# A change to a kernel

A Trainium2 kernel in raw Bass. Each change is traced through the code before it is run; then its result is given, and at the end why.

## The inputs

From the reference program:

~~~python
D_MODEL = 1024
BATCH = 1
SEQ = 256
DEPTH = 1
HEAD_DIM = 64
NSA_HEADS = 8
NSA_KV_GROUPS = 2
NSA_HPG = NSA_HEADS // NSA_KV_GROUPS
NSA_WIDTH = NSA_HEADS * HEAD_DIM
NSA_KV_WIDTH = NSA_KV_GROUPS * HEAD_DIM
CMP_LEN = 32
CMP_STRIDE = 16
CMP_HIDDEN = 2 * HEAD_DIM
SLC_BLOCK = 64
SLC_TOPN = 16
WINDOW = 512
MOBA_HEADS = 8
MOBA_WIDTH = MOBA_HEADS * HEAD_DIM
MOBA_BLOCK = 256
MOBA_TOPK = 3
TOTAL_HEADS = NSA_HEADS + MOBA_HEADS
Q_CHUNK = 32
RMS_EPS = 1e-6
COL_WIDTHS = (NSA_WIDTH, 6 * NSA_KV_WIDTH, 3 * NSA_HEADS, NSA_WIDTH, 3 * MOBA_WIDTH, MOBA_WIDTH, 2 * D_MODEL)
IN_COLS = NSA_WIDTH + 6 * NSA_KV_WIDTH + 3 * NSA_HEADS + NSA_WIDTH + 3 * MOBA_WIDTH + MOBA_WIDTH + 2 * D_MODEL
GRID_W = 64
CTX_LEN = 256
H_A = 8
KV_A = 2
G_A = H_A // KV_A
DH_A = 64
WINDOW_2 = 128
BLOCK = 128
BAND = BLOCK + 2 * WINDOW_2
H_B = 8
NOPE_B = 64
ROPE_B = 32
V_B = 64
Q_RANK = 384
KV_RANK = 256
MLA_SCALE = (NOPE_B + ROPE_B) ** -0.5
W_QA = H_A * DH_A
W_KA = KV_A * DH_A
def setup_inputs(seed=0):
    out = dict(first_inputs(seed))
    for name, value in second_inputs(seed + 1).items():
        if name != "x":
            out[name + "_2"] = value
    return out
def setup_inputs(seed=0):
    import zlib
    import numpy as np
    out = dict(_drawn_inputs(seed))
    spreads = {}
    factors = {'cmp_pe_k': 8.0,
     'ctx_2': 4.127,
     'b_mod_2': 8.0,
     'norm_attn_2': 8.0,
     'norm_ffn_2': 8.0,
     'sink_2': 8.0,
     'q_norm_2': 8.0,
     'kv_norm_2': 8.0,
     'w_q_up_2': 4.202}
    for name, (base, spread) in spreads.items():
        noise = np.random.default_rng([zlib.crc32(name.encode()), seed]).standard_normal(out[name].shape)
        drawn = base * np.exp(spread * noise) if base else spread * noise
        out[name] = __import__('jax').numpy.asarray(drawn.astype(out[name].dtype))
    for name, factor in factors.items():
        out[name] = (out[name] * factor).astype(out[name].dtype)
    return out
~~~

## The kernel

This version passes the check below. Parts that the changes do not touch are left out, as marked.

~~~python
from contextlib import ExitStack
import numpy as np
import concourse.bass as bass
from concourse import mybir
F32 = mybir.dt.float32
F32R = mybir.dt.float32r
ALU = mybir.AluOpType
ACT = mybir.ActivationFunctionType
AX_X = mybir.AxisListType.X
P = 128
S = 256
TOK = S // P
D = 1024
KC = D // P
HD = 64
EPS = 1e-6
FAR = 1e30
# ... lines 18 to 21 left out
CMPW = 16
# ... lines 23 to 29 left out
MLA_SCALE = float(QK) ** -0.5
E = 16
CAP = 32
CHOSEN = 64
# ... lines 34 to 40 stand in the diff
WARM = {"slT": 2, "cuT": 5}
# ... lines 42 to 48 stand in the diff
        i = n - N_DENSE
        if i in (3, 9):
            return 10 if i == 3 else 9
# ... lines 52 to 58 stand in the diff
WIDTH = {"W2": 280, "X2": 416}
DENSE = ["xT00", "xT01", "xT10", "xT11", "rB", "qa0", "qa1", "kvc", "kvs", "va0", "va1", "qb0", "qb1",
         "kb0", "cH", "kb1", "cT", "vb0", "cK", "vb1", "cS", "za0", "za1", "cP", "zb0", "zb1",
         "cO0", "cO1", "gA00", "gA10", "yaT0", "gA01", "yaT1", "gA11", "modT0", "wa00", "ybT0",
# ... lines 63 to 75 stand in the diff
GROUPS = [name for name in DENSE + TAIL if name not in ROUTER]
BANK_OF = {name: n % 2 for n, name in enumerate(GROUPS)} | ROUTER
# ... lines 78 to 88 stand in the diff
            "X0": "xa10", "QU": "qu10", "KU1": "xkv11", "OUT0": "ou10", "OUT1": "ou11"}
NSA, WIN, MOBA = range(3)
UNITS = [(NSA, j) for j in range(4)] + [(WIN, j) for j in range(4)] + [(MOBA, j) for j in range(4)]
ROUND_AFTER = {name: r for r, name in enumerate(
    ["qb0", "qb1", "kb0", "kb1", "vb0", "vb1", "za0", "za1", "zb0", "zb1", "gA00", "gA10", "gA01", "gA11"])}
SPLIT_AT = {"WO0": {"wb01": (2, 0), "mT01": (0, 1), "mT11": (0, 1)}, "WO1": {"wo10": (3, 1)}, "X2": {"clT": (0, 4)}}
def schedule():
    out = []
    for name in DENSE:
# ... lines 98 to 100 left out
        def quarters(when):
            for sl, at in SPLIT_AT.items():
                for _ in range(at.get(name, (0, 0))[when]):
                    k = SPLIT.index(sl)
                    out.append(("split", (k, sum(i == ("split", (k, q)) for i in out for q in range(4)))))
        quarters(0)
        out.append(("dense", name))
        quarters(1)
        if name == "rB":
            out += [("split", (0, q)) for q in range(4)]
        if name == "xkv10":
            out += [("pair", 0), ("mask", 0), ("mask", 1), ("soften", 0), ("soften", 1)]
# ... lines 113 to 118 stand in the diff
            out.append(("mod kept", KEPT_AFTER[name]))
        for k in VEC_AFTER.get(name, []):
            out.append(("vec", k))
        if name in ROUND_AFTER:
            r = ROUND_AFTER[name]
            if r < len(UNITS):
                out.append(("score", r))
            if 0 <= r - 1 < len(UNITS):
                out.append(("turn", r - 1))
            if 0 <= r - 2:
                out.append(("pv", r - 2))
        if name == "cO1":
            out.append(("ya", 0))
        if name == "gA11":
            out.append(("yb", 0))
        if name == "wa11":
            out.append(("context", 0))
# ... lines 136 to 139 left out
def build(nc, A, out):
    ctx = ExitStack()
    with ctx:
        def sem(name):
            return ctx.enter_context(nc.semaphore(name))
# ... lines 145 to 154 left out
        x_sb = sb("x_sb", TOK * D)
# ... lines 156 to 158 left out
        rows = sb("rows", TOK * D)
        tabs = sb("tabs", 4096)
        mo = sb("mo", 4096)
        qk = sb("qk", 5120)
# ... lines 163 to 174 left out
        def view(tensor, start, cols, pattern=None, **sizes):
            v = tensor[:, start:start + cols]
            return v.rearrange(pattern, **sizes) if pattern else v
        def tiny(cols):
            a = used.get("small", 0)
            used["small"] = a + cols
            assert a + cols <= 1600
            return small[:, a:a + cols]
        def slot(name):
            b = BUFFER[STREAM.index(name)]
            if b < 2:
                return ring[:, b * SLOT:(b + 1) * SLOT]
            if b < 4:
                return parts[:, (b - 2) * SLOT:(b - 1) * SLOT]
            return {4: qk, 5: tabs, 6: mo, 7: vvc}[b][:, 0:SLOT]
# ... lines 190 to 199 left out
        def thirds(name):
            first = 2 * TURN[STREAM.index(name)] - 2
# ... lines 202 to 302 left out
        mod = view(modr, 0, 512)
        csil_row = view(modr, 512, 1024)
        bias = [view(tabs, 3072, 512), view(lat, 1024, 512)]
# ... lines 306 to 310 left out
        ohT = view(qk, 4096, 1024, "p (g s) -> p g s", g=NG)
# ... lines 312 to 315 left out
        gcol = tiny(KC)
        nat = tiny(KC)
        nff = tiny(KC)
        nfc = tiny(KC)
        modc = tiny(96)
        mc = modc.rearrange("p (v q) -> p v q", v=2)
        qn = tiny(3)
        kvn = tiny(2)
        sink = tiny(8)
        iota = tiny(CAP)
        wr = tiny(KC * 32).rearrange("p (c e) -> p c e", c=KC)
        fold = tiny(E)
        cc = tiny(2 * KC)
        ccE = tiny(2 * KC)
        csil = tiny(KC * 32).rearrange("p (c v) -> p c v", c=KC)
        gates = tiny(48).rearrange("p (t i) -> p t i", t=TOK)
        ss = tiny(16)
        rs = tiny(16)
        half = tiny(4)
        mx = tiny(8).rearrange("p (u i) -> p u i", u=2)
        nm = tiny(8).rearrange("p (u i) -> p u i", u=2)
        sums = tiny(48).rearrange("p (u i) -> p u i", u=12)
        rc = tiny(48).rearrange("p (u i) -> p u i", u=12)
        cst = tiny(48).rearrange("p (i n) -> p i n", i=3)
        mx2 = tiny(32)
        nm2 = tiny(32)
        sm2 = tiny(32)
        sk2 = tiny(32)
        rc2 = tiny(32)
        scl = tiny(4 * KC).rearrange("p (i c) -> p i c", i=4)
        aff = tiny(32).rearrange("p (t e) -> p t e", t=TOK)
        rst = tiny(8)
# ... lines 348 to 354 stand in the diff
        top8 = tiny(8)
        chose = tiny(2 * E)
        tri = tiny(P + 1)
        partial = view(modr, 1024, 256, "p (t s) -> p t s", t=TOK)
        bank = [ctx.enter_context(nc.psum_tensor(f"bank{i}", [P, 512], F32)) for i in range(8)]
        DB = [bank[i] for i in (0, 1, 3, 4, 5, 6, 7, 2)]
        MB = bank[2]
# ... lines 362 to 364 left out
        OB = (VB, MB)
# ... lines 366 to 374 left out
        mod_used = sem("mod_used")
# ... lines 376 to 414 left out
        mod_kept = sem("mod_kept")
        cond_row_out = sem("cond_row_out")
        cond_row_in = sem("cond_row_in")
        vec_in = [sem(f"vec_in{i}") for i in range(4)]
# ... lines 419 to 424 stand in the diff
        masked = sem("masked")
        maxed = sem("maxed")
        exps = sem("exps")
# ... lines 428 to 485 left out
        def filled(eng, name):
            eng.wait_ge(d_ready[BANK_OF[name]], USE_OF[name])
        def kept(eng, name):
            eng.wait_ge(d_free[BANK_OF[name]], USE_OF[name])
# ... lines 490 to 505 left out
        def released(eng, name):
# ... lines 507 to 510 left out
            elif name[0] == "M":
                eng.wait_ge(mod_used, int(name[1:]) + 1)
# ... lines 513 to 546 left out
        def _(eng):
            stream = A["stream"]
            for t in range(TOK):
                eng.dma_start(xn[:, t, :], A["x"][t * P:(t + 1) * P, :]).then_inc(x_in[t], 16)
            def load_piece(name, j):
                n = STREAM.index(name)
                pieces = slot_pieces(name)
                at = sum(piece.shape[1] for piece in pieces[:j])
                where = third_in[thirds(name)[j] % 3] if BUFFER[n] == 8 else slot_in[BUFFER[n]]
                eng.dma_start(pieces[j], stream[n, :, at:at + pieces[j].shape[1]]).then_inc(where, 16)
            def early_slots():
# ... lines 558 to 577 left out
                eng.dma_start(slot("D0.0")[:, 0:SLOT // 2], stream[n, :, 0:SLOT // 2]).then_inc(out_half_in, 16)
                filled(eng, "ou11")
                eng.dma_start(slot("D0.0")[:, SLOT // 2:], stream[n, :, SLOT // 2:]).then_inc(slot_in[3], 16)
# ... lines 581 to 588 left out
                n = STREAM.index(REUSED)
                eng.dma_start(x_sb[:, 512:2048], stream[n, :, 0:1536]).then_inc(side_in, 16)
            for n, name in enumerate(STREAM[:-4]):
# ... lines 592 to 597 left out
                if before:
# ... lines 599 to 601 left out
                    if name == "G1.0":
                        eng.wait_ge(half_used, 2)
                        eng.dma_start(slot(name)[:, 0:SLOT // 2], stream[n, :, 0:SLOT // 2]).then_inc(half_in[1], 16)
                    released(eng, STREAM[before[-1]])
                    if name == "X0":
                        filled(eng, LAST_USE["X2"])
# ... lines 608 to 613 left out
                elif name == "G1.0":
                    eng.dma_start(slot(name)[:, SLOT // 2:], stream[n, :, SLOT // 2:]).then_inc(slot_in[b], 16)
                elif name == "W0":
                    for h in range(2):
                        a = SLOT // 2 * h
                        eng.dma_start(slot(name)[:, a:a + SLOT // 2], stream[n, :, a:a + SLOT // 2])\
# ... lines 620 to 625 left out
                if name == "W1":
                    for dst, x in constants:
                        eng.dma_start(dst, A[x]).then_inc(const_in, 16)
                    eng.dma_start(sink, A["sink"].to_broadcast([P, 8])).then_inc(const_in, 16)
                if name == "W4":
                    released(eng, "W2")
                    eng.dma_start(tabs[:, 0:8 * CAUSAL], A["nsa_table"]).then_inc(nsa_table_in, 16)
                    for i in range(2):
                        eng.dma_start(bias[i], A["mod_bias"][:, 512 * i:512 * i + 512]).then_inc(bias_in[i], 16)
                if name == "W5":
                    eng.wait_ge(cond_ready, 1)
                    eng.dma_start(cond_row.rearrange("o (p c) -> p (o c)", p=P), csil_col).then_inc(cond_row_out, 16)
                if name == "M1":
                    eng.wait_ge(cond_row_out, 16)
# ... lines 640 to 649 stand in the diff
                    kept(eng, "cO1")
                    eng.dma_start(cn, A["ctx"].rearrange("(t p) d -> p t d", p=P)).then_inc(ctx_in, 16)
                    eng.dma_start(post, A["norm_post"].to_broadcast([P, D])).then_inc(post_in, 16)
                for k in VEC_LOADS.get(name, []):
# ... lines 654 to 657 left out
                    eng.dma_start(vec_at[k % 4], A["vecs"][k]).then_inc(vec_in[k % 4], 16)
            for h in range(2):
                for i in range(4):
                    name = f"D{NG - 1}.{i}"
                    n = STREAM.index(name)
                    if h == 0:
                        released(eng, STREAM[max(k for k in range(n) if BUFFER[k] == BUFFER[n])])
                    a, b = SLOT // 2 * h, SLOT // 2 * h + SLOT // 2
                    if name == STREAM[-1] and h == 1:
# ... lines 667 to 676 left out
        def _(eng):
            act = nc.scalar
            steps = [0]
            def own(ins):
                steps[0] += 1
                ins.then_inc(act_step, 1)
                eng.wait_ge(act_step, steps[0])
            eng.dma_start(gcol, A["norm_pre"]).then_inc(gain_in, 16)
            eng.dma_start(ident[:, :], A["ident"]).then_inc(early_in, 16)
# ... lines 686 to 696 left out
            for t in range(TOK):
                eng.wait_ge(x_in[t], 16)
                sum_squares(xn[:, t, :], t, pt[:, 0:D])
            def turned_mod(name, dst, add, mult):
                filled(eng, name)
                t = int(name[-2])
                for c in range(4):
                    k = 4 + c
                    ins = act.activation(dst[:, k, t * P:(t + 1) * P], D_(name)[:, c * P:(c + 1) * P], ACT.Identity,
                                         bias=add[:, k:k + 1], scale=mult[:, k:k + 1])
                leave(ins, name)
            def soften(u):
                eng.wait_ge(u_neg, u + 1)
                if u < 16:
# ... lines 711 to 714 left out
                    act.activation(sk2[:, u:u + 1], sink[:, h:h + 1], ACT.Exp, bias=nm2[:, u:u + 1]).then_inc(u_sink, 1)
# ... lines 716 to 719 left out
            for kind, n in SCHEDULE:
                if kind == "split":
# ... lines 722 to 725 left out
                    if name == "X2":
                        eng.wait_ge(split_v, 4 * SPLIT.index("WO1") + 4)
# ... lines 728 to 730 left out
                    copy(quarter(high, name, q), quarter(slot(name), name, q)).then_inc(split_a, 1)
# ... lines 732 to 748 left out
                elif kind == "dense":
# ... lines 750 to 791 left out
                    elif name == "cT":
# ... lines 793 to 810 left out
                    elif name in ("cxT01", "cxT11"):
                        turned_mod(name, hcT, mc[:, 1, 0:8], scl[:, 1, :])
                    elif name in ("hT01", "hT11"):
                        turned_mod(name, hfull, mc[:, 0, 0:8], scl[:, 0, :])
                        t = int(name[2])
                        if t == 0:
                            eng.wait_ge(x1_ready, 2)
                            sum_squares(xn[:, 1, :], 9, sp[:, 0:D])
# ... lines 819 to 829 left out
                    elif name[:2] == "wo":
# ... lines 831 to 833 left out
                        if h == 1:
                            kept(eng, f"wo{t}0")
                            kept(eng, name)
                            sum_squares(rn[:, t, :], 4 + t, sp[:, 0:D])
                            if t == 0:
                                eng.wait_ge(x1_ready, 1)
                                sum_squares(xn[:, 0, :], 8, sp[:, 0:D])
                    elif name[:2] == "xa":
                        filled(eng, name)
# ... lines 843 to 850 stand in the diff
                        if h == 1:
                            kept(eng, name)
                            kept(eng, f"xa{t}2")
# ... lines 854 to 897 left out
            def chosen(src, g):
                for c in range(4):
                    ins = act.activation(xs[:, c, :], src[:, c * P:(c + 1) * P], ACT.Identity,
                                         bias=mc[:, 0, 24 + c:25 + c], scale=scl[:, 2, c:c + 1])
                return ins
            def soft(t):
                eng.wait_ge(logit_max, t + 1)
                act.activation(aff[:, t, :], logit[:, t, :], ACT.Exp, bias=rst[:, t:t + 1],
# ... lines 906 to 911 left out
            for name in TAIL:
# ... lines 913 to 929 left out
                elif name[:2] == "gx" and int(name[2]) % 2:
                    filled(eng, name)
                    c = int(name[2])
                    leave(act.activation(xs[:, c, :], D_(name)[:, 0:P], ACT.Identity,
                                         bias=mc[:, 0, 24 + c:25 + c], scale=scl[:, 2, c:c + 1]), name)
# ... lines 935 to 958 left out
        def _(eng):
# ... lines 960 to 962 left out
            pool.memset(qk[:, 1024:2048], 0.0).then_inc(cleared, 1)
            pool.memset(csil, 0.0)
# ... lines 965 to 968 left out
            for n, (k, w) in enumerate([(0, 1), (1, 1), (2, 2), (6, 2), (4, 1), (8, 1), (5, 1), (9, 1), (10, 2), (12, 2),
# ... lines 970 to 982 left out
                pool.tensor_tensor(rs[:, k:k + w], ss[:, k:k + w], half[:, 2:3].to_broadcast([P, w]), ALU.pow)\
                    .then_inc(roots, 1)
                if n == 1:
# ... lines 986 to 994 stand in the diff
            def begin(name):
                if USE_OF[name] >= 2:
                    eng.wait_ge(d_free[BANK_OF[name]], USE_OF[name] - 1)
                return D_(name)
            def turn(dst, src, n=P, m=P):
                return pe_.transpose(dst, src, ident[0:n, 0:n])
# ... lines 1001 to 1005 left out
            def product(o, lhs, rhs, chunks):
                for c in range(chunks):
                    ins = pe_.matmul(o, lhs(c), rhs(c), start=(c == 0), stop=(c == chunks - 1))
                return ins
            def parts_product(name, outs_, lhs, rhs, chunks, quarter=0, last=False):
                k = SPLIT.index(name)
                for i, o in enumerate(outs_):
                    for c in range(chunks):
                        if not last and i == 0 and c % 2 == 0:
                            eng.wait_ge(split_v, 4 * k + quarter + c // 2 + 1)
                        for n, (a, b) in enumerate(((0, 0), (0, 1), (1, 0))):
                            ins = pe_.matmul(o, lhs(a, c, i), rhs(b, c, i), start=(c == 0 and n == 0),
                                             stop=(c == chunks - 1 and n == 2))
                        if last and i == len(outs_) - 1 and c % 2 == 1 and c < chunks - 1:
# ... lines 1020 to 1023 left out
            def turned_products(name, sl, col, last):
                w, u = split_weights, (uhigh, xlow)
                return parts_product(sl, [D_(name)[:, 0:S], D_(name)[:, S:2 * S]],
                                     lambda a, c, i: w[a][:, c, col + P * i:col + P * i + P], lambda b, c, i: u[b][:, c, :],
                                     KC, 0, last)
            def split_rows(name, sl, t, low, last, width=512):
                w, u = x2_weights if sl == "X2" else split_weights, (uhigh, low)
                return parts_product(sl, [D_(name)[:, 0:width]], lambda a, c, i: u[a][:, c, t * P:(t + 1) * P],
                                     lambda b, c, i: w[b][:, c, 0:width], KC, 0, last)
            def rows_product(name, w, col, width, t, src, dst=0, chunks=KC):
                return product(D_(name)[:, dst:dst + width], lambda c: src[:, c, t * P:(t + 1) * P],
                               lambda c: w[:, c, col:col + width], chunks)
# ... lines 1036 to 1040 left out
            def weights(name, chunks, width):
                return slot(name)[:, 0:chunks * width].rearrange("p (c n) -> p c n", c=chunks)
            def done(ins, name):
                ins.then_inc(d_ready[BANK_OF[name]], 1)
            def first_queries(name, half_):
                w = weights("W0", KC, 512)
                for i in range(2):
                    col = 256 * int(name[2]) + P * i
                    for c in range(4 * half_, 4 * half_ + 4):
                        ins = pe_.matmul(D_(name)[:, S * i:S * i + S], w[:, c, col:col + P], u32[:, c, :],
                                         start=(c == 0 and i == 0), stop=(c == KC - 1 and i == 1))
                return ins
            def spread_roots():
                eng.wait_ge(roots, TOK)
                begin("rB")
                for t in range(TOK):
                    ins = pe_.matmul(D_("rB")[:, t * P:(t + 1) * P], rs[:, t:t + 1].to_broadcast([P, P]), ident[:, :],
                                     start=True, stop=True)
                done(ins, "rB")
            def unread(n, o=TB[0]):
# ... lines 1061 to 1067 stand in the diff
                    a = 32 * (c % 4)
                    ins = pe_.matmul(D_(name)[a:a + 32, 0:1], wr[:, c, :], mc[:, 0, 24 + c:25 + c], start=(c < 4),
                                     stop=(c >= 4), tile_position=(0, a))
                done(ins, name)
            def dense(name):
                if name == "lgb":
                    shift_sums(name)
                elif name[:2] == "xT":
                    t, h = int(name[2]), int(name[3])
                    if name == "xT00":
                        eng.wait_ge(cleared, 1)
                        for _ in range(8):
                            pe_.matmul(TB[0][:, 0:P], qk[:, 1024:1152], qk[:, 1152:1280], start=True, stop=True)
# ... lines 1081 to 1086 left out
                elif name == "rB":
# ... lines 1088 to 1098 left out
                elif name in ("qa0", "qa1", "qb0", "qb1", "kb0", "kb1"):
# ... lines 1100 to 1112 left out
                elif name[:2] in ("va", "vb", "za", "zb", "gA", "gB"):
                    t = int(name[2])
                    sl = {"va": "W2", "vb": "W5", "za": "W6", "zb": "W7", "gA": "W8", "gB": "W10"}[name[:2]]
                    if name[:2] in ("gA", "gB") and name[3] == "1":
                        sl = {"gA": "W9", "gB": "W11"}[name[:2]]
                    begin(name)
                    done(split_rows(name, sl, t, xlow, t == 1, WIDTH.get(sl, 512)), name)
                elif name == "cH":
# ... lines 1121 to 1123 left out
                    w = slot("WC").rearrange("p (i l e) -> p i l e", i=2, l=LP)
# ... lines 1125 to 1184 left out
                elif name[:4] == "modT":
                    r = int(name[4])
                    eng.wait_ge(mod_kept, r + 1)
# ... lines 1188 to 1198 left out
                elif name in ("ck0", "ck1", "cc0", "cc1"):
# ... lines 1200 to 1205 left out
                    width = 256 if name[1] == "k" else 288
# ... lines 1207 to 1238 left out
                elif name[:2] == "hT":
                    t, h = int(name[2]), int(name[3])
                    eng.wait_ge(normed, 5 + t)
                    if name == "hT00":
                        eng.wait_ge(outs, len(UNITS))
                    turn_tiles(name, rn[:, t, 512 * h:512 * h + 512])
                elif name[:2] == "xa":
# ... lines 1246 to 1250 left out
                    done(split_rows(name, sl, t, hlow, t == 1, WIDTH.get(sl, 512)), name)
# ... lines 1252 to 1269 left out
                elif name[:2] == "qu":
                    t, h = int(name[2]), int(name[3])
                    if name == "qu01":
                        arrived(eng, "QU")
# ... lines 1274 to 1276 left out
                    w = weights("QU", 3, 768)
# ... lines 1278 to 1295 left out
            def mod_slot(n):
                arrived(eng, f"M{n}")
                if n == 0:
# ... lines 1299 to 1309 stand in the diff
                kind, j = UNITS[u]
                q = qbT if kind == MOBA else qaT
                k = {NSA: ksw[:, 0, :], WIN: ksw[:, 1, :], MOBA: kbT[:, j, :]}[kind]
                return q[:, j, :], k
            def scores_free(s):
                if s == 1:
                    eng.wait_ge(u_masked, 2)
                if s == 2:
                    for x in [x for x in DENSE if x not in ROUTER][-2:]:
# ... lines 1319 to 1323 left out
            def window_scores(s):
# ... lines 1325 to 1329 left out
                for b in range(2):
                    j, _, q = unit_of(2 * s)
                    h = slice(HD * b, HD * b + HD)
                    pe_.matmul(score_bank(2 * s + b)[:, :], qwT[h, j, q * P:(q + 1) * P], kwin[h, :], start=True, stop=True,
                               tile_position=(HD * b, 0)).then_inc(u_scores, 1)
            for kind, n in SCHEDULE:
# ... lines 1336 to 1342 left out
                elif kind == "mod":
                    mod_slot(n)
                elif kind == "score":
# ... lines 1346 to 1350 left out
                    if n == 8:
                        for x in ("qb0", "qb1", "kb0", "kb1"):
# ... lines 1353 to 1355 left out
                    for t, a, w in ((1, P, S), (0, 0, P)):
                        for b in range(2):
                            h = slice(HD * b, HD * b + HD)
                            ins = pe_.matmul(SB[b][:, a:a + w], q[h, t * P:(t + 1) * P], k[h, 0:w], start=True, stop=True,
# ... lines 1360 to 1421 left out
            def pair_pv(p, tiles):
                if 0 in tiles:
# ... lines 1424 to 1427 left out
                    else:
                        if p == 0:
                            kept(eng, "kr")
                        else:
                            eng.wait_ge(mod_kept, 2)
# ... lines 1433 to 1711 left out
        def _(eng):
# ... lines 1713 to 1715 left out
            def own(ins):
                steps[0] += 1
                ins.then_inc(dve_step, 1)
                eng.wait_ge(dve_step, steps[0])
            def mean_begun(k, w, width, n_squares):
                eng.wait_ge(squares, n_squares)
                dve.tensor_scalar(ss[:, k:k + w], ss[:, k:k + w], 1.0 / width, EPS, ALU.mult, ALU.add).then_inc(means, 1)
# ... lines 1723 to 1807 left out
            def unit_out(u):
                kind, j = UNITS[u]
                eng.wait_ge(pvs, u + 1)
                own(dve.reciprocal(rc[:, u, :], sums[:, u, :]))
                if kind != MOBA:
                    i = 8 * (kind + 1) + j
                    own(dve.tensor_tensor(rc[:, u, :].rearrange("p (b q) -> p b q", b=2),
# ... lines 1815 to 1855 left out
            def unit_scale(u):
                eng.wait_ge(u_recip, u + 1)
                dve.tensor_scalar(soft_at[u % 4], soft_at[u % 4], rc2[:, u:u + 1], None, ALU.mult).then_inc(u_norm, 1)
# ... lines 1859 to 1864 stand in the diff
                eng.wait_ge(vec_in[k % 4], 16 * (k // 4 + 1))
                dve.tensor_tensor_reduce(vec_at[k % 4], vec_at[k % 4], csil_row, 1.0, 0.0, ALU.mult, ALU.add,
                                         mc[:, 0, 32 + k:33 + k]).then_inc(vec_used, 1)
# ... lines 1868 to 1874 stand in the diff
                if kind == "split":
                    n, q = n
                    name = SPLIT[n]
                    eng.wait_ge(split_a, 4 * n + q + 1)
                    high, low = x2_parts if name == "X2" else (weight_parts, weight_parts[:, SLOT:])
                    dve.tensor_tensor(quarter(low, name, q), quarter(slot(name), name, q),
# ... lines 1881 to 1891 left out
                    if u >= 2:
                        eng.wait_ge(pvs, u - 1)
                    dve.tensor_copy(ptn[:, u % 2, 1, :], TB[1][:, 0:CAUSAL]).then_inc(turned_b, 1)
# ... lines 1895 to 1903 stand in the diff
                    eng.wait_ge(outs, 8)
                    kept(eng, "cO1")
                    dve.tensor_tensor(mo[:, 2048:3072], mo[:, 2048:3072], zz[:, 0:1024], ALU.mult).then_inc(ya_ready, 1)
# ... lines 1907 to 1909 left out
                elif kind == "context":
                    eng.wait_ge(ctx_in, 16)
                    for t in range(TOK):
                        own(dve.tensor_tensor_reduce(sp[:, 0:D], cn[:, t, :], cn[:, t, :], 1.0, 0.0, ALU.mult,
                                                     ALU.add, ss[:, 2 + t:3 + t]))
                    mean_root(2, 2, D, 2)
# ... lines 1916 to 1918 left out
                elif kind == "dense":
                    name = n
                    if name[:2] == "xT":
# ... lines 1922 to 1928 left out
                        if h == 1:
                            mean_begun(t, 1, D, t + 1)
                    elif name == "rB":
# ... lines 1932 to 1960 left out
                    elif name == "va1":
                        kept(eng, name)
                        own(dve.tensor_scalar(gates, gates, 0.5, 0.5, ALU.mult, ALU.add))
# ... lines 1964 to 2163 left out
            def softened(t):
                name = ("ls0", "lg1")[t]
                filled(eng, name)
                if t == 0:
                    dve.tensor_copy(shift, D_(name)[:, E:2 * E]).then_inc(shift_ready, 1)
# ... lines 2169 to 2285 left out
def shape_tables():
# ... lines 2287 to 2290 left out
    def table(sl):
# ... lines 2292 to 2296 left out
        return out.reshape(P, -1)
    end = np.arange(N_CMP) * 16 + 31
    cd = (q[:, None] - end[None, :]).astype(np.float32)
    bias = np.full((P, 2, 4, 2, CMPW), -FAR, np.float32)
    mask = np.zeros((P, 2, 4, 2, CMPW), np.float32)
    for t in range(2):
        for j in range(4):
            for g in range(2):
                d = cd[t * P:(t + 1) * P]
                bias[:, t, j, g, :N_CMP] = np.where(d >= 0, -np.float32(slopes[0::2][4 * g + j]) * d, -FAR)
# ... lines 2307 to 2310 left out
    def rotary(n):
# ... lines 2312 to 2315 left out
        cos = np.concatenate([c, c], 2).reshape(S, 4 * n)
        sin = np.concatenate([-s, s], 2).reshape(S, 4 * n)
        return [np.concatenate([m[0:P], m[P:S]], 1) for m in (cos, sin)]
    rope = np.concatenate(rotary(16) + rotary(8), 1).astype(np.float32)
    return {
        "ident": np.eye(P, dtype=np.float32), "nsa_table": table(slopes[0::2]), "moba_table": table(slopes[1::2]),
        "cmp_bias": bias.reshape(P, -1), "cmp_mask": mask.reshape(P, -1), "window_mask": win.reshape(P, -1),
# ... lines 2323 to 2325 left out
def chunks(w):
    return w.reshape(-1, P, w.shape[1]).transpose(1, 0, 2)
def stream_of(a):
# ... lines 2329 to 2338 left out
    qu, ku = a["w_q_up_2"][0].reshape(384, 8, 96), a["w_kv_up_2"][0].reshape(256, 8, 128)
    qu = np.concatenate([qu[:, :, 0:64].reshape(384, -1), qu[:, [0, 2, 1, 3, 4, 6, 5, 7], 64:].reshape(384, -1)], 1)
    ku = np.concatenate([ku[:, :, 0:64].reshape(256, -1), ku[:, :, 64:].reshape(256, -1)], 1)
    ckv, kr = w2[:, 1152:1408], w2[:, 1408:1440]
    parts |= {"C0": w2[:, 512:768], "C1": np.concatenate([ckv, kr], 1), "X0": w2[:, pair],
              "X1": np.concatenate([w2[:, 512:768], ckv], 1), "X2": np.concatenate([w2[:, 768:1152], kr], 1),
              "WA": a["w_branch_a"][0], "WB": a["w_branch_b"][0], "QU": qu,
              "KU0": ku, "KU1": ku}
    out_rows = np.concatenate([pair, np.arange(512, D)])
# ... lines 2348 to 2350 left out
    flat = {n: chunks(p).reshape(P, -1) for n, p in parts.items()}
    for n, width in WIDTH.items():
        flat[n] = np.pad(chunks(parts[n]), ((0, 0), (0, 0), (0, 512 - width))).reshape(P, -1)
    for n in ("WA", "WB"):
# ... lines 2355 to 2362 stand in the diff
            e = a[src][0][EG * g:EG * g + EG]
            e = e.reshape(EG, -1, P, e.shape[2]).transpose(2, 0, 1, 3)
            for i in range(4):
                w = e[:, :, 2 * i:2 * i + 2] if m != "D" else e[:, :, i].reshape(P, EG, 2, 512)
                flat[f"{m}{g}.{i}"] = w.transpose(0, 2, 1, 3).reshape(P, -1)
                if f"{m}{g}.{i}" == STREAM[-1]:
                    q = w[:, :, 1].reshape(P, EG, 2, 256).transpose(0, 2, 1, 3).reshape(P, -1)
                    flat[STREAM[-1]] = np.concatenate([flat[STREAM[-1]][:, 0:SLOT // 2], q], 1)
    for n, name in enumerate(STREAM):
        out[n, :, :flat[name].shape[1]] = flat[name]
    return out
def host_arrays(a):
    col = lambda v: np.ascontiguousarray(v.reshape(-1, P).T)
    pe = np.concatenate([a[f"cmp_pe_{k}_"].reshape(LP, P).T for k in "kv"], 1)
# ... lines 2377 to 2388 stand in the diff
    }
def kernel(**inputs):
    import concourse.bacc as bacc
    from concourse.bass_utils import run_bass_kernel_spmd
# ... lines 2393 to 2400 left out
    y = nc.dram_tensor("out_y", (S, D), F32, kind="ExternalOutput").ap()
    build(nc, args, y)
    got = run_bass_kernel_spmd(nc, [arrays], core_ids=[0])
    return got.results[0]["out_y"].reshape(1, S, D)
~~~

## The check

Each version is built for the chip and then run in the instruction-level simulator with its race detector on. The run must end, and the outputs must be finite and agree with the reference within bounds. A version can fail by a data race, a semaphore race, a deadlock, NaN or inf, wrong values, a read of memory that it has not written, or a refusal by the build. The simulator fills memory that was never written with NaN and refuses most reads of bytes that still belong to an earlier tile. The race detector takes semaphore waits and drains, with what follows from them, as order. Queue order serves between TensorE's matmuls and transposes, except in the row-tile case below; on another engine it does not order a compute instruction's write after an earlier compute instruction's read, whatever the distance. It also counts as data races, when nothing orders them, two engines on one PSUM bank and 32-partition quadrant, reads included; two matmuls from different row tiles of one tiling mode into one bank and quadrant; and two Pool instructions in which different Q7 cores both read or both write the same 16 partitions, the cores being counted from each operand's start partition. A wait on an engine's compute instruction covers its earlier compute instructions. Most reads of SBUF or PSUM bytes last written under another tensor's name are refused, padding included.

## Change 1, to the kernel above

~~~diff
--- before.py
+++ after.py
@@ -34,7 +34,7 @@
 EG = 4
 NG = E // EG
 STREAM = (["W0", "W1", "W2", "W3", "W4", "M0", "WC", "W5", "M1", "W6", "M2", "W7", "M3", "W8", "M4", "W9", "M5",
-           "WA", "M6", "W10", "M7", "W11", "WB", "C0", "WO0", "C1", "WO1", "X2", "KU0",
+           "WA", "W10", "W11", "WB", "C0", "WO0", "C1", "WO1", "X2", "KU0",
            "X1", "X0", "QU", "KU1", "OUT0", "OUT1"]
           + [f"{m}{g}.{i}" for g in range(NG) for m in ("G", "U", "D") for i in range(4)])
 N_DENSE = STREAM.index("G0.0")
@@ -42,7 +42,7 @@
 BUFFERS = 11
 AHEAD = 11
 SECOND = STREAM.index("WA")
-LATE = {"C0": 0, "WO0": 4, "C1": 1, "WO1": 0, "KU0": 1, "X2": 4, "X1": 1, "X0": 0, "QU": 1, "KU1": 0, "OUT0": 2, "OUT1": 3}
+LATE = {"WA": 0, "W10": 1, "W11": 4, "WB": 1, "C0": 0, "WO0": 4, "C1": 1, "WO1": 0, "KU0": 1, "X2": 4, "X1": 1, "X0": 0, "QU": 1, "KU1": 0, "OUT0": 2, "OUT1": 3}
 EXPERT_CYCLE = [0, 1, 4, 5, 6, 7, 2, 3, 8]
 def buffer_of(n):
     if n >= N_DENSE:
@@ -52,7 +52,7 @@
         return EXPERT_CYCLE[(i - (i > 3) - (i > 9)) % len(EXPERT_CYCLE)]
     if STREAM[n] == "W2":
         return 5
-    return (n - (n > 2)) % 2 if n < SECOND else LATE.get(STREAM[n], (0, 4, 1)[(n - SECOND) % 3])
+    return (n - (n > 2)) % 2 if n < SECOND else LATE[STREAM[n]]
 BUFFER = [buffer_of(n) for n in range(len(STREAM))]
 TURN = [BUFFER[:n + 1].count(BUFFER[n]) for n in range(len(STREAM))]
 SPLIT = [n for n in STREAM if n in ("WA", "WB", "WO0", "WO1") or n != "W0" and n[0] in "WX" and n[1:].isdigit()]
@@ -63,13 +63,13 @@
          "wa10", "ybT1", "wa01", "wa11", "gB00", "gB10", "cxT00", "cxT01", "cxT10", "cxT11",
          "gB01", "gB11", "wb00", "ck0", "wb10", "mT00", "ck1", "mT10", "wb01", "wb11", "mT01",
          "mT11", "wo00", "cc0", "cc1", "wo10", "clT", "wo01", "wo11", "ckv00", "ckv10",
-         "hT00", "hT01", "ckv01", "ckv11", "modT1", "hT10", "hT11",
+         "hT00", "hT01", "ckv01", "ckv11", "hT10", "hT11",
          "xa02", "xa12", "xa01", "xa11", "xa00", "lq0",
          "xa10", "lq1", "lk0", "lk1", "kr", "qu01", "qu00", "lgb", "qu11", "qu10", "kwT", "xkv00", "qwT0", "qwT1",
          "xkv10", "xkv01", "qr", "xkv11"]
 TAIL = ["ou00", "ou01", "ou10", "rT00", "rT01", "rT10", "ou11", "rT11", "rT12", "lg1", "afT", "slT", "cuT", "gx0", "gx1", "gx2", "gx3",
         "gx4", "gx5", "gx6", "gx7"]
-ROUTER = {"xT10": 2, "xT11": 3, "rB": 4, "cxT00": 2, "cxT01": 3, "cxT10": 4, "cxT11": 5, "mT01": 2, "modT1": 4, "mT11": 4,
+ROUTER = {"xT10": 2, "xT11": 3, "rB": 4, "cxT00": 2, "cxT01": 3, "cxT10": 4, "cxT11": 5, "mT01": 2, "mT11": 4,
           "hT00": 6, "hT01": 5, "lq0": 2, "lq1": 3, "lk0": 2, "lk1": 3, "afT": 0, "slT": 1,
           "rT00": 2, "rT01": 3, "rT10": 4, "rT11": 5, "rT12": 0, "lgb": 4, "kwT": 5, "qwT0": 6, "qwT1": 7, "lg0": 2, "ls0": 7, "hT10": 2, "hT11": 3, "qr": 4, "kr": 6, "lg1": 6, "cuT": 1,
           **{f"gx{c}": (2, 7)[c % 2] for c in range(KC)}}
@@ -78,11 +78,13 @@
 REUSED = next(STREAM[n] for n in range(N_DENSE, len(STREAM)) if BUFFER[n] in BUFFER[N_DENSE:n])
 ORDER = DENSE + TAIL[:TAIL.index("ou11")] + ["lg0", "ls0"] + TAIL[TAIL.index("ou11"):]
 USE_OF = {name: sum(BANK_OF[m] == BANK_OF[name] for m in ORDER[:n + 1]) for n, name in enumerate(ORDER)}
-MOD_AFTER = {"qb1": 0, "cT": 1, "za0": 2, "za1": 3, "cO1": 4, "gA11": 5, "wa10": 6, "wa11": 7}
-KEPT_AFTER = {"za1": 0, "wa11": 1}
+MOD_AFTER = {"qb1": 0, "cT": 1, "za0": 2, "za1": 3, "cO1": 4, "gA11": 5}
+KEPT_AFTER = {"za1": 0, "wa10": 1}
+N_SHIFT = 8
+SHIFT_AFTER = {"vb1": 0, "za0": 1, "za1": 2, "zb0": 3, "zb1": 4, "gA00": 5, "gA10": 6, "gA01": 7}
 N_VEC = 16
 VEC_AFTER = {"wa10": [0], "ybT1": [1], "cxT11": [2, 3, 4, 5], "wb00": [6, 7], "mT00": [8, 9], "wo00": [10, 11, 12, 13], "cc0": [14, 15]}
-VEC_LOADS = {"W9": [0, 1], "M7": [2, 3], "W11": [4, 5], "WO0": [6, 7, 8, 9], "C1": [10, 11], "WO1": [12, 13, 14, 15]}
+VEC_LOADS = {"W9": [0, 1], "W11": [2, 3, 4, 5], "WO0": [6, 7, 8, 9], "C1": [10, 11], "WO1": [12, 13, 14, 15]}
 LAST_USE = {"W0": "qa1", "W1": "kvs", "W2": "va1", "W3": "qb1", "W4": "kb1", "W5": "vb1", "W6": "za1", "W7": "zb1",
             "W8": "gA10", "W9": "gA11", "W10": "gB10", "W11": "gB11", "WA": "wa11", "WB": "wb11", "WC": "cH",
             "C0": "ck1", "C1": "cc1", "KU0": "ckv11", "WO0": "wo10", "WO1": "wo11", "X2": "xa12", "X1": "xa11",
@@ -113,6 +115,8 @@
         if name == "xkv11":
             out += [("pair", 1), ("scale", 0), ("scale", 1), ("mask", 2), ("mask", 3), ("soften", 2), ("soften", 3),
                     ("scale", 2)]
+        if name in SHIFT_AFTER:
+            out.append(("shift", SHIFT_AFTER[name]))
         if name in MOD_AFTER:
             out.append(("mod", MOD_AFTER[name]))
         if name in KEPT_AFTER:
@@ -348,7 +352,8 @@
         logit = tiny(2 * E).rearrange("p (t e) -> p t e", t=TOK)
         shift = tiny(E)
         shift_part = tiny(1)
-        vec_bias = tiny(N_VEC)
+        vec_bias = tiny(N_SHIFT + N_VEC)
+        shift_at = view(qk, 4096, 1024)
         csil_col = tiny(KC)
         affT = view(pt, 1024, 256)
         work = view(pt, 1280, 256)
@@ -419,6 +424,9 @@
         vec_used = sem("vec_used")
         cond_row = nc.dram_tensor("cond_row", (1, D), F32, kind="Internal").ap()
         gate_row_out = sem("gate_row_out")
+        shift_in = sem("shift_in")
+        shift_used = sem("shift_used")
+        shifted = sem("shifted")
         gate_row_in = sem("gate_row_in")
         gate_row = nc.dram_tensor("gate_row", (1, D), F32, kind="Internal").ap()
         scores = sem("scores")
@@ -640,10 +648,10 @@
                     eng.dma_start(csil_row, cond_row.to_broadcast([P, D])).then_inc(cond_row_in, 16)
                 if name == "WO0":
                     eng.wait_ge(mod_kept, 2)
-                    for h in range(2):
-                        eng.dma_start(gate_row[:, 512 * h:512 * h + 512], mod[32 * h:32 * h + 1, :]).then_inc(gate_row_out, 16)
+                    for j in range(4):
+                        eng.dma_start(gate_row[:, 256 * j:256 * j + 256], mod[32 * j:32 * j + 1, 0:256]).then_inc(gate_row_out, 16)
                 if name == "KU0":
-                    eng.wait_ge(gate_row_out, 32)
+                    eng.wait_ge(gate_row_out, 64)
                     eng.wait_ge(vec_used, 13)
                     eng.dma_start(gG, gate_row.to_broadcast([P, D])).then_inc(gate_row_in, 16)
                 if name == "W9":
@@ -843,8 +851,8 @@
                         t, h = int(name[2]), int(name[3])
                         w = 512 if h < 2 else 416
                         if name == "xa01":
-                            kept(eng, "modT1")
-                            eng.wait_ge(gate_row_out, 32)
+                            eng.wait_ge(shifted, 1)
+                            eng.wait_ge(gate_row_out, 64)
                             eng.wait_ge(vec_used, N_VEC)
                             eng.dma_start(modr[:, 0:1024], A["window_mask"]).then_inc(wmask_in, 16)
                         copy(px[:, t, 512 * h:512 * h + w], D_(name)[:, 0:w], name)
@@ -986,9 +994,17 @@
                     eng.wait_ge(blocks_ready, 2)
                     pool.memset(view(vc, 512, 512), 0.0).then_inc(zeroed, 1)
                     both = [t_.rearrange("p (a b) -> p a b", a=4) for t_ in (tabs[:, 0:8 * CAUSAL], A["moba_table"])]
+                    def load_shifts(first, last):
+                        for k in range(first, last):
+                            if k:
+                                eng.wait_ge(shift_used, k)
+                            eng.dma_start(shift_at, A["shifts"][k]).then_inc(shift_in, 16)
+                    eng.wait_ge(cond_row_in, 16)
                     for i in range(2):
+                        load_shifts(2 * i, 2 * i + 2)
                         eng.wait_ge(masked, 6 + 2 * i)
                         eng.dma_start(both[0][:, i::2], both[1][:, i::2]).then_inc(moba_table_in[i], 16)
+                    load_shifts(4, N_SHIFT)
         @block.tensor
         def _(eng):
             pe_ = nc.tensor
@@ -1061,7 +1077,7 @@
                 for _ in range(n):
                     turn(o[:, 0:P], ident[:, :])
             def shift_sums(name):
-                kept(eng, "modT1")
+                eng.wait_ge(shifted, 1)
                 eng.wait_ge(const_in, 16 * (len(constants) + 1))
                 begin(name)
                 for c in range(KC):
@@ -1299,11 +1315,12 @@
                     eng.wait_ge(cond_ready, 1)
                 if n % 4 == 0 and n:
                     eng.wait_ge(mod_kept, n // 4)
-                w = slot(f"M{n}").rearrange("p (k n) -> p k n", k=2)
-                for k in range(2):
+                ks, width = (2, 512) if n < 4 else (4, 256)
+                w = slot(f"M{n}").rearrange("p (k n) -> p k n", k=ks)
+                for k in range(ks):
                     for j in range(4):
-                        c = n % 4 * 2 + k
-                        ins = pe_.matmul(MB[32 * j:32 * j + 32, :], csil[:, c, :], w[:, k, 512 * j:512 * j + 512],
+                        c = n % 4 * ks + k
+                        ins = pe_.matmul(MB[32 * j:32 * j + 32, 0:width], csil[:, c, :], w[:, k, width * j:width * j + width],
                                          start=(c == 0), stop=(c == KC - 1), tile_position=(0, 32 * j))
                 ins.then_inc(mod_used, 1)
             def operands(u):
@@ -1859,6 +1876,15 @@
             def unit_recip(u):
                 eng.wait_ge(u_exp, u + 1)
                 dve.reciprocal(rc2[:, u:u + 1], sm2[:, u:u + 1]).then_inc(u_recip, 1)
+            def vector_shift(k):
+                if k == 0:
+                    eng.wait_ge(cond_row_in, 16)
+                eng.wait_ge(shift_in, 16 * (k + 1))
+                dve.tensor_tensor_reduce(shift_at, shift_at, csil_row, 1.0, 0.0, ALU.mult, ALU.add,
+                                         mc[:, 0, 24 + k:25 + k]).then_inc(shift_used, 1)
+                if k == N_SHIFT - 1:
+                    eng.wait_ge(shift_used, N_SHIFT)
+                    dve.tensor_tensor(mc[:, 0, 24:32], mc[:, 0, 24:32], vec_bias[:, 0:8], ALU.add).then_inc(shifted, 1)
             def vector_mod(k):
                 if k == 0:
                     eng.wait_ge(cond_row_in, 16)
@@ -1868,7 +1894,7 @@
                 if k % 8 == 7:
                     a = k - 7
                     eng.wait_ge(vec_used, k + 1)
-                    own(dve.tensor_tensor(mc[:, 0, 32 + a:40 + a], mc[:, 0, 32 + a:40 + a], vec_bias[:, a:a + 8], ALU.add))
+                    own(dve.tensor_tensor(mc[:, 0, 32 + a:40 + a], mc[:, 0, 32 + a:40 + a], vec_bias[:, a + 8:a + 16], ALU.add))
                     if k == 7:
                         own(dve.scalar_tensor_tensor(scl[:, 2, :], mc[:, 0, 32:40], 1.0, nff, ALU.add, ALU.mult))
             for kind, n in SCHEDULE:
@@ -1895,9 +1921,14 @@
                 elif kind == "pv":
                     unit_out(n)
                 elif kind == "mod kept":
-                    eng.wait_ge(mod_used, 4 * n + 4)
+                    width = 512 if n == 0 else 256
+                    if n == 1:
+                        filled(eng, "modT0")
+                    eng.wait_ge(mod_used, 4 + 2 * n)
                     eng.wait_ge(bias_in[n], 16)
-                    dve.tensor_tensor(mod, MB[:, :], bias[n], ALU.add).then_inc(mod_kept, 1)
+                    dve.tensor_tensor(mod[:, 0:width], MB[:, 0:width], bias[n][:, 0:width], ALU.add).then_inc(mod_kept, 1)
+                elif kind == "shift":
+                    vector_shift(n)
                 elif kind == "vec":
                     vector_mod(n)
                 elif kind == "ya":
@@ -2355,8 +2386,10 @@
         flat[n] = chunks(parts[n]).reshape(P, 4, 2, 512).transpose(0, 2, 1, 3).reshape(P, -1)
     flat["WC"] = np.concatenate([chunks(a[f"cmp_w1_{k}"][0].reshape(-1, P)).reshape(P, -1) for k in "kv"], 1)
     wm = chunks(a["w_mod_2"][0])
-    for n in range(8):
-        flat[f"M{n}"] = wm[:, 2 * (n % 4):2 * (n % 4) + 2, 2048 * (n // 4):2048 * (n // 4) + 2048].reshape(P, -1)
+    for n in range(4):
+        flat[f"M{n}"] = wm[:, 2 * n:2 * n + 2, 0:2048].reshape(P, -1)
+    for n in range(2):
+        flat[f"M{4 + n}"] = wm[:, 4 * n:4 * n + 4, 2048:3072].reshape(P, -1)
     out = np.zeros((len(STREAM), P, SLOT), np.float32)
     for g in range(NG):
         for m, src in (("G", "w_gate_2"), ("U", "w_up_2"), ("D", "w_down_2")):
@@ -2377,12 +2410,15 @@
     cond = np.stack([col(a["c_2"]), col(a["c_ctx_2"])], 2).reshape(P, -1)
     mod_bias = np.zeros((4, 32, 3, 512), np.float32)
     mod_bias[:, 0:2] = a["b_mod_2"][0].reshape(3, 4, 1, 512).transpose(1, 2, 0, 3)
+    mod_bias[:, 0:2, 1, 0:256] = a["b_mod_2"][0, 2048:3072].reshape(4, 1, 256)
+    pieces = lambda w, n: w.reshape(KC, P, n, P).transpose(2, 3, 1, 0).reshape(n, P, D)
     return {
         "stream": stream_of(a), "x": a["x"][0], "ctx": a["ctx_2"][0],
         "norm_pre": col(a["norm_pre"][0]), "norm_post": a["norm_post"], "norm_attn": col(a["norm_attn_2"][0]),
         "norm_ffn": col(a["norm_ffn_2"][0]), "norm_final": col(a["norm_final_2"].reshape(-1)),
-        "mod_bias": mod_bias.reshape(P, -1), "vec_bias": col(a["b_mod_2"][0, 4096:]),
-        "vecs": a["w_mod_2"][0][:, 4096:].reshape(KC, P, N_VEC, P).transpose(2, 3, 1, 0).reshape(N_VEC, P, D), "q_norm": col(a["q_norm_2"][0]),
+        "mod_bias": mod_bias.reshape(P, -1), "vec_bias": col(a["b_mod_2"][0, 3072:]),
+        "shifts": pieces(a["w_mod_2"][0][:, 3072:4096], N_SHIFT), "vecs": pieces(a["w_mod_2"][0][:, 4096:], N_VEC),
+        "q_norm": col(a["q_norm_2"][0]),
         "kv_norm": col(a["kv_norm_2"][0]), "sink": a["sink_2"], "cond": cond, "pe": pe,
         "w2k": np.concatenate([a["cmp_w2_k"][0]] * 2, 1), "w2v": a["cmp_w2_v"][0],
         "w_router": np.pad(chunks(a["w_router_2"][0]), ((0, 0), (0, 0), (0, 32 - E))).reshape(P, -1), **shape_tables(),
~~~

### Trace

1. The hunks, in order.
 - STREAM drops M6 and M7. LATE now names WA 0, W10 1, W11 4, WB 1, and `buffer_of` reads LATE directly.
 - DENSE and ROUTER drop modT1, which was on bank index 4.
 - MOD_AFTER stops at 5, and KEPT_AFTER puts keep 1 after wa10. N_SHIFT and SHIFT_AFTER are new, and the VEC_LOADS of M7 move to W11.
 - `schedule` emits "shift". `vec_bias` grows to 24 columns, and `shift_at` is qk[:, 4096:5120]. New semaphores are shift_in, shift_used and shifted.
 - The gate row leaves as four DMAs of 256, with its count waits at 64.
 - The ACT wait at xa01 and the PE wait in `shift_sums` move from modT1 to shifted.
 - Pool issues eight shift loads around the two MoBA table loads.
 - `mod_slot` takes 4 chunks of width 256 for M4 and M5.
 - DVE gains `vector_shift`, a new bias offset and a narrower keep.
 - Host packing changes for M4, M5, mod_bias, vec_bias, shifts and vecs.

2. Stream buffers. WA stays at index 17. W9 (n=15) gives 14%2=0 and M5 (n=16) gives 15%2=1. Then WA is 0, W10 1, W11 4, WB 1, C0 0. WA follows W9, W10 follows M5, WB follows W10, and C0 now follows WA instead of M7. These predecessors are found with `before[-1]`, and TURN counts itself. Buffer 4 had M6 as its first tenant and now has W11. The guard on a first load over qk, which holds live q and k tiles, is in lines left out. It cannot be checked whether it goes by buffer or by name. W11 is issued later than M6 was, but lateness on the queue is not an order in itself.

3. Dense banks. modT1 was in ROUTER, so GROUPS never contained it and the alternating parity stays. USE_OF is recomputed, and the next tenant of index 4 after mT11 is lgb, whose `begin` waits for the preceding use. The two printed `kept(eng, "modT1")` calls are both replaced.

4. M4 and M5. A slot of 4096 columns viewed with k=4 gives 1024 per chunk, and j selects 256j to 256j+256. For n=4, c runs 0..3; for n=5, it runs 4..7. `start` falls at c=0 and `stop` at c=7. Host `wm[:, 4 * n:4 * n + 4, 2048:3072]` is [128, 4, 1024], in the same order. The four column tiles write different quadrants, so the first-matmul clears do not meet; the Trainium skill's PSUM page gives the zero region as bank by written quadrant. All 32 rows of each quadrant are written, so `MB[:, 0:width]` is wholly fresh.

5. Counts of the keep. `wait_ge(mod_used, 4 + 2 * n)` is 4 for n=0 and 6 for n=1. mod_used reaches 6 after M5, scheduled after gA11, which precedes modT0. Could DVE overwrite mod while modT0 is still being transposed? The new `filled(eng, "modT0")` waits for the group's completion, so no. DVE reaches it after wa10, and PE issues modT0 before wa10, so there is no cycle. M4 waits for mod_kept 1, raised at za1, earlier than cO1.

6. Gate row. Partition 32j holds row 0 of columns 2048+256j onward. Four DMAs fill gate_row[0:1024] and raise 64, the value in both printed waits. The bias assignment broadcasts (4,1,256) to (4,2,256) in slice 1, columns 0:256, matching `bias[1][:, 0:256]`.

7. Shift buffer. SLOT is 4096, from two chunks of 2048, so slot 4 ends at column 4096 and W11 does not touch `shift_at`. The printed tenant of 4096..5119 is `ohT`, by its name a one-hot for the experts. The initial memset covers 1024:2048 only. Attention tiles named in left-out lines might reach this range; the printed shapes of qaT, qbT, kbT and ksw come to about 1024+1024+1024+512=3584 columns. Nothing printed places a live dense tile above 4096.

8. Pool against DVE.
 - Load 0 waits for cond_row_in. Load 1 waits for shift_used 1, from shift 0 after vb1. Pool then waits for masked 6; unit 5 is scored in the vb1 round.
 - Table 0 goes out. Load 2 waits for shift_used 2 (za0) and load 3 for 3 (za1). Pool then waits for masked 8, unit 7 of the za1 round.
 - Table 1 goes out. Load 4 waits for 4 (zb0), and the last load waits for 7 (gA10).
 - Could shift 3 at zb0 block the mask that frees its load? Load 3 precedes the masked 8 wait, so no. Shift 4 at zb1 needs load 4, after masked 8 and shift 3, both earlier. Unit 8 at zb0 needs table 0, issued already. Unit 10 at gA00 needs table 1, if its heads lie there; that table is issued before load 4.
 - Pool's next root, n=2, serves the context sums after wa11, after shift 7 at gA01. No cycle closes. The blocks_ready 2 signal is in left-out lines, but its name ties it to cH's input, before vb1.

9. Races on the shift buffer. Each reload waits for shift_used k, completion of the reduce that reads and rewrites the tile. Each reduce waits for 16(k+1), and only one load is in flight, so no partial count of another DMA can stand in. The DMA page of the Trainium skill warns of exactly that mixing, and it cannot occur here. csil_row is awaited through cond_row_in; its issue follows M1 on the sync queue, and M1 itself is used at cT, before vb1.

10. The final add. It waits for shift_used 8 before reading mc[:, 0, 24:32], which closes the same-engine read after write. It reads vec_bias[:, 0:8]. Does DVE hold an order after that constant load? `vector_shift` has no const_in wait, and the load and the earlier DVE waits are left out. The old first read came after wb00, the new one after gA01, so this moved read stays open. PE and ACT consumers get shifted before lgb and xa01, and DVE consumers in the tail follow `filled` groups that PE issued after lgb.

11. modr reuse. The mask load covers modr 0:1024. ACT has shifted 1, gate_row_out 64 and vec_used 16. Those cover the shift reads of csil_row, the DMA reads of mod and the vec reads; PE's modT0 read is before mod_kept 2 and so before the gate DMA.

12. Values. `pieces` gives element p*8+c in each row, as for vecs, and the cond row is "(p c)". vec_bias starts at 3072, so piece k of 4096 onward is column k+8, matching `a + 8:a + 16`. Shift piece k is column k and lands in mc 24+k.

13. Vec loads. W11 now issues k=2..5. k=4 reuses vec_at 0 after vec 0 at wa10, and wa10 needs only WA, loaded earlier. W11 itself is issued before these waits. The printed `tiny` columns sum to 1459 with the growth, under 1600.

14. Weighing. No printed line yields a certain fault. Open are the first-tenant guard of buffer 4 and the order of vec_bias before shift 7, either of which would be a data race. The riskiest new access is Pool's repeated DMA into qk[:, 4096:5120], closed by `eng.wait_ge(shift_used, k)` together with `eng.wait_ge(shift_in, 16 * (k + 1))`. The forecast is a pass.

Verdict before the run: it passes the check (chance of passing: 73 in 100).

### Result

The version passed the check.

## Why change 1 passed

A near version failed with a data race:

~~~text
RaceCondition: Single-core race (core 0)
WRITE(modr_58) without proper synchronization with prior op READ(modr_58) which is PE instruction #961, but this WRITE is only synchronized with PE instructions through #954.
Prior Instruction I-2369 :  PE Matmult wait:S[d_free1]>=15 out=[dt.float32@bank1_set:[[512, 128], [1, 128]]] in=[dt.float32@ident_62_set:[[128, 128], [1, 128]], dt.float32@modr_58_set:[[1536, 128], [1, 128]]] start_tensor_calc=True stop_tensor_calc=True is_transpose=True tile_size=(128, 128) tile_position=(0, 0) 
[cut]
~~~

From that version to this one:

~~~diff
--- before.py
+++ after.py
@@ -80,5 +80,5 @@
 USE_OF = {name: sum(BANK_OF[m] == BANK_OF[name] for m in ORDER[:n + 1]) for n, name in enumerate(ORDER)}
 MOD_AFTER = {"qb1": 0, "cT": 1, "za0": 2, "za1": 3, "cO1": 4, "gA11": 5}
-KEPT_AFTER = {"za1": 0, "gA11": 1}
+KEPT_AFTER = {"za1": 0, "wa10": 1}
 N_SHIFT = 8
 SHIFT_AFTER = {"vb1": 0, "za0": 1, "za1": 2, "zb0": 3, "zb1": 4, "gA00": 5, "gA10": 6, "gA01": 7}
@@ -1923,4 +1923,6 @@
                 elif kind == "mod kept":
                     width = 512 if n == 0 else 256
+                    if n == 1:
+                        filled(eng, "modT0")
                     eng.wait_ge(mod_used, 4 + 2 * n)
                     eng.wait_ge(bias_in[n], 16)
~~~

The delicate point is the second write of `mod` while PE still reads the first. In the old kernel keep 1 waited for `mod_used` 8, raised by M7 after wa11. PE issues that after modT0, and a wait on an engine's compute instruction covers its earlier compute instructions, so the transposes were covered. With six M slots keep 1 waits for 6, raised by M5 after gA11 and before modT0, so that count no longer covers them. The keep's place after wa10 puts it behind modT0 in the schedule, where DVE has already waited for the transposes' completion at its own modT0 step; `filled(eng, "modT0")` repeats that wait and closes no cycle.

The near version kept after gA11 without that wait. Its message names a PE transpose reading `modr_58` into bank 1 with `d_free1>=15`. Recounting the non-ROUTER groups puts modT0 at position 31, bank 1, sixteenth use, so `begin` waits for exactly 15. The WRITE is cut and likely is the `tensor_tensor` into `mod`. Which of the two edits alone suffices: not run. The deciding rule is in the Trainium skill's architecture overview: engines run in parallel and are ordered only by semaphores. The message applies it.

On a chip. No chip run of this version is shown, and a pass in the simulator leaves that open.

The trace in hindsight. The forecast was right. Step 5 decided it: it asked whether DVE could overwrite mod during modT0 and closed that with `filled(eng, "modT0")`. Step 14 ranked the Pool reload as riskier, though the near failure lay in step 5's lines. Recounted: 1459 printed small columns, the shift waits 1 to 7, and the gate count 64 all hold. Step 7's "about 1024+1024+1024+512=3584" rests on left-out shapes, and step 8's "Unit 10 at gA00 needs table 1" and its `blocks_ready` remark on left-out lines. Under the check, the pass settles the open doubts on buffer 4's first tenant and on `vec_bias` before shift 7.

To carry over. When steps are dropped from a counted chain, recompute which reads on the counting engine the lowered wait still covers; here the overwrite had to come behind a wait that covers a reader issued after the new last increment.
